# A change to a kernel

A Trainium2 kernel in raw Bass. Each change is traced through the code before it is run; then its result is given, and at the end why.

## The inputs

From the reference program:

~~~python
D_MODEL = 1024
BATCH = 1
SEQ = 1024
DEPTH = 1
MIX_W = D_MODEL
M_HEADS = 4
M_HEAD_DIM = MIX_W // (2 * M_HEADS)
M_W = M_HEADS * M_HEAD_DIM
M_CHUNK = 128
CONV_K = 5
N_GATE = 4 * M_HEADS
A_HEADS = 4
A_V_DIM = (MIX_W - M_W) // A_HEADS
A_NOPE = A_V_DIM
A_ROPE = A_NOPE // 2
A_W = A_HEADS * A_V_DIM
Q_LORA = 3 * D_MODEL // 8
KV_LORA = D_MODEL // 4
ROPE_BASE = 10000.0
Q_BLOCK = 128
N_GROUPS = 4
EXP_PER_GROUP = 8
N_EXPERTS = N_GROUPS * EXP_PER_GROUP
TOP_K = 2
D_EXPERT = D_MODEL // 2
MOE_BLOCK = 128
POS_OFFSET_MAX = 1024
LN_EPS = 1e-5
RMS_EPS = 1e-6
IN_SIZES = (M_W, M_W, M_W, M_W, N_GATE, Q_LORA, KV_LORA, A_ROPE)
N_IN = 4 * M_W + N_GATE + Q_LORA + KV_LORA + A_ROPE
kernel_name = 'hymba_mlstm_mla_hmoe_deepnorm_encoder'
_drawn_inputs = setup_inputs
def setup_inputs(seed: int = 0) -> dict:
    key = jax.random.key(seed)
    ks = iter(jax.random.split(key, 48))
    f32 = jnp.float32
    L, D = DEPTH, D_MODEL
    beta = (8.0 * DEPTH) ** -0.25
    def nrm(shape, scale):
        return scale * jax.random.normal(next(ks), shape, f32)
    x = nrm((BATCH, SEQ, D), 1.0)
    c = nrm((BATCH, D), 1.0)
    positions = (jnp.arange(SEQ, dtype=jnp.int32)[None, :]
                 + jax.random.randint(next(ks), (BATCH, 1), 0, POS_OFFSET_MAX, dtype=jnp.int32))
    fb = jnp.linspace(3.0, 6.0, M_HEADS, dtype=f32)
    zb = jnp.zeros((M_HEADS,), f32)
    gate_base = jnp.stack([zb, fb, zb, fb])
    return {
        'x': x,
        'c': c,
        'positions': positions,
        'w_ada': nrm((L, D, 6 * D), 0.5 * D ** -0.5),
        'b_ada': nrm((L, 6 * D), 0.02),
        'w_in': nrm((L, D, N_IN), D ** -0.5),
        'conv_w': nrm((L, CONV_K, 2 * M_W), CONV_K ** -0.5),
        'conv_b': nrm((L, 2 * M_W), 0.02),
        'gate_b': gate_base[None] + nrm((L, 4, M_HEADS), 0.1),
        'mh_norm_g': 1.0 + nrm((L, M_W), 0.02),
        'q_norm_g': 1.0 + nrm((L, Q_LORA), 0.02),
        'kv_norm_g': 1.0 + nrm((L, KV_LORA), 0.02),
        'w_uq': nrm((L, Q_LORA, A_HEADS * (A_NOPE + A_ROPE)), Q_LORA ** -0.5),
        'w_ukv': nrm((L, KV_LORA, A_HEADS * (A_NOPE + A_V_DIM)), KV_LORA ** -0.5),
        'attn_norm_g': 1.0 + nrm((L, A_W), 0.02),
        'w_out': nrm((L, MIX_W, D), beta * MIX_W ** -0.5),
        'ln1_g': 1.0 + nrm((L, D), 0.02),
        'ln1_b': nrm((L, D), 0.02),
        'w_rg': nrm((L, D, N_GROUPS), D ** -0.5),
        'b_rg': nrm((L, N_GROUPS), 0.01),
        'w_re': nrm((L, D, N_EXPERTS), D ** -0.5),
        'b_re': nrm((L, N_EXPERTS), 0.01),
        'w_gate': nrm((L, N_EXPERTS, D, D_EXPERT), D ** -0.5),
        'w_up': nrm((L, N_EXPERTS, D, D_EXPERT), D ** -0.5),
        'w_down': nrm((L, N_EXPERTS, D_EXPERT, D), beta * D_EXPERT ** -0.5),
        'ln2_g': 1.0 + nrm((L, D), 0.02),
        'ln2_b': nrm((L, D), 0.02),
    }
def setup_inputs(seed=0):
    import zlib
    import numpy as np
    out = dict(_drawn_inputs(seed))
    spreads = {}
    factors = {'conv_b': 8.0,
     'mh_norm_g': 22.0,
     'q_norm_g': 8.0,
     'kv_norm_g': 4.097,
     'attn_norm_g': 14.253,
     'b_rg': 8.0,
     'b_re': 5.828,
     'ln2_g': 7.73,
     'ln2_b': 7.83}
    for name, (base, spread) in spreads.items():
        noise = np.random.default_rng([zlib.crc32(name.encode()), seed]).standard_normal(out[name].shape)
        drawn = base * np.exp(spread * noise) if base else spread * noise
        out[name] = jnp.asarray(drawn.astype(out[name].dtype))
    for name, factor in factors.items():
        out[name] = (out[name] * factor).astype(out[name].dtype)
    return out
~~~

## The kernel

This version passes the check below. Parts that the changes do not touch are left out, as marked.

~~~python
from contextlib import ExitStack, contextmanager
import numpy as np
import concourse.bass as bass
from concourse import mybir
F32 = mybir.dt.float32
I32 = mybir.dt.int32
ALU = mybir.AluOpType
ACT = mybir.ActivationFunctionType
AX = mybir.AxisListType.X
P = 128
D = 1024
T = 1024
TT = T // P
KD = D // P
H = 4
HD = 128
QL, KVL, RO = 384, 256, 64
# ... lines 18 to 24 left out
QSCALE = HD ** -0.5
ASCALE = (HD + RO) ** -0.5
BIG = 1e30
EARLY = 2 * D // 512
# ... lines 29 to 36 left out
PC = 256
# ... lines 38 to 67 left out
        self.eng, self.sem, self.n, self.off = eng, sem, 0, 0
# ... lines 69 to 88 left out
class Kernel:
    def __init__(self, nc, ins, out):
        self.nc, self.i, self.out = nc, ins, out
        self.ctx = ExitStack()
        self.live = []
        self.scratch_dram()
    def sb(self, name, shape, dt=F32, ctx=None):
        return (ctx or self.ctx).enter_context(self.nc.sbuf_tensor(name, shape, dt))
    def sem(self, name):
        self.live.append(self.nc.alloc_semaphore(name=name))
        return self.live[-1]
    def clear_semaphores(self, kept=()):
        self.nc.clear_and_free_semaphores([s for s in self.live if not any(s is k for k in kept)])
        self.nc.all_engine_barrier()
        self.live = list(kept)
    def scratch_dram(self):
        d = lambda n, s, dt=F32: self.nc.dram_tensor(n, s, dt, kind="Internal").ap()
        self.u2d = d("u2_rows", (T, D))
        self.x1d = d("x1_rows", (T, D))
        self.ybuf = d("expert_rows", (2 * T, D))
        self.md = d("m_rows_by_head", (2, H, T))
        self.ad, self.bd = d("a_rows_by_head", (2 * H * T,)), d("log_f_sums", (2 * TT * H,))
    def build(self):
        nc = self.nc
        with self.ctx:
            self.ps = self.ctx.enter_context(nc.psum_tensor("ps", [P, 8, 512], F32))
            self.cst = self.sb("cst", [P, C_END])
            self.gate2 = self.sb("gate2", [P, D])
            self.lg = self.sb("logits", [P, TT, NG + E])
            self.br = self.sb("b_router", [P, NG + E])
            with ExitStack() as mix:
                self.mod = self.sb("mod", [P, 5, D], ctx=mix)
                self.rlat = self.sb("lat_rstd", [P, 2, TT], ctx=mix)
                self.tab = self.sb("sin_cos", [P, 2, TT, 32], ctx=mix)
                self.lat_g = self.sb("lat_g", [P, QL // P + KVL // P], ctx=mix)
                self.kr2 = self.sb("kr_rotated", [P, TT, 2, RO], ctx=mix)
                self.hm = self.sb("mlstm_rows", [P, TT, H * HD], ctx=mix)
                self.lat_in = self.sb("lat_in", [P, TT * (QL + KVL + RO)], ctx=mix)
                by_tile = lambda at, n: self.lat_in[:, TT * at:TT * (at + n)].rearrange("p (t n) -> p t n", t=TT)
                self.cq, self.ckv, self.kr = by_tile(0, QL), by_tile(QL, KVL), by_tile(QL + KVL, RO)
                self.gt = self.sb("gates", [P, TT, 16], ctx=mix)
                self.uT = self.sb("uT", [P, KD, T], ctx=mix)
                with ExitStack() as up:
                    self.vaug = self.sb("vaug", [P, TT, H, HD + 1], ctx=up)
                    with ExitStack() as first:
                        self.ca = self.sb("c_act", [P, KD], ctx=up)
                        self.wt = self.sb("w_in_tok", [P, KD, NTOK], ctx=first)
                        self.s_wqk = [self.sem(f"w_qk_loaded{j}") for j in range(2)]
                        self.w_qk = self.mod[:, 2:4, :].rearrange("p j (k n) -> p j k n", k=KD)
                        self.project_tokens()
                    self.qkT = self.sb("qkT", [P, 8, T], ctx=up)
                    self.project_channels(up)
                    self.mlstm(up)
                self.clear_semaphores(kept=[*self.s_gg, self.s_wkv])
                self.s_wo = self.sem("w_out_loaded")
                self.wo = self.uT[:]
                self.oa = self.lat_in[:, 0:TT * H * HD].rearrange("p (t n) -> p t n", t=TT)
                self.ag, self.ro, self.sqh = self.sb("attn_g", [P, H * HD], ctx=mix), self.sb("oa_rstd", [P, TT], ctx=mix), self.sb("oa_sq", [P, H * HD], ctx=mix)
                self.s_ag, self.s_osq, self.s_oms, self.s_ostd, self.s_oan = (self.sem(n) for n in (
# ... lines 148 to 154 stand in the diff
    def c(self, at, n=P, parts=P):
        return self.cst[0:parts, at:at + n]
    def keep_clocked(self, bank, n):
        for _ in range(n):
            self.nc.tensor.matmul(self.ps[:, bank, :], self.c(C_ID), self.cst[:, 0:512], start=True, stop=True)
    def project_tokens(self):
        nc, ps, cst, mod = self.nc, self.ps, self.cst, self.mod
        s_rest, s_const, s_c, s_cact, s_brow = self.sem("const_rest_loaded"), self.sem("const_loaded"), self.sem("c_loaded"), self.sem("c_activated"), self.sem("b_ada_loaded")
        s_w = [self.sem(f"w_ada_step{i}_loaded") for i in range(len(STEPS))]
        s_wt = [self.sem(f"w_in_step{i}_loaded") for i in range(len(STEPS))]
        s_mm, s_part, s_col, s_bcol, s_mod, s_um = (self.sem(n) for n in (
            "mod_partial", "mod_partial_copied", "mod_columns", "b_ada_turned", "mod_ready", "first_tiles_modulated"))
        s_x = [self.sem(f"x_loaded{j}") for j in range(2)]
        s_var, s_std, s_xn, s_tr = self.sem("var1_ready"), self.sem("std1_ready"), self.sem("x_tile_normed"), self.sem("x_tile_turned")
        s_ua, s_ud = self.sem("uT_low_chunks"), self.sem("uT_high_chunks")
        s_g = [self.sem(f"proj_group{g}") for g in range(4)]
        s_e = [self.sem(f"proj_evacuated{g}") for g in range(4)]
        s_v, s_one, s_zr = self.sem("proj_dve"), self.sem("ones_col"), self.sem("zero_row_ready")
        x_t = self.i["x"].rearrange("(t p) d -> t p d", p=P)
        w_ada = self.i["w_ada"].rearrange("(p k) n -> p k n", k=KD)
        w_t = self.i["w_in"].rearrange("(k p) n -> p k n", p=P)[:, :, 1024:]
        homes = (mod[:, 0:2, :].rearrange("p a d -> p (a d)"), self.lat_in[:], self.hm[:].rearrange("p t n -> p (t n)"),
                 self.vaug[:].rearrange("p t h e -> p (t h e)"), mod[:, 2:4, :].rearrange("p a d -> p (a d)"))
        w = [home[:, 0:KD * 2 * (k1 - k0) * P].rearrange("p (k j n) -> p k j n", k=KD, j=2) for home, (k0, k1) in zip(homes, STEPS)]
        ca, wt = self.ca, self.wt
        cols = [(0, 512), (512, 512), (1024, 400), (1424, 320)]
        first_cols = [(0, 512), (512, 512), (1024, 512), (1536, 208)]
        CKV2 = first_cols[2][1] - 16 - QL
        first_at = [[(2, 0), (3, 0), (4, 0), (5, 0)], [(0, 0), (1, 0), (6, 0), (5, 208)]]
        with ExitStack() as x, nc.Block() as block:
            cc = self.sb("c_cols", [P, KD], ctx=x)
            brow = self.sb("b_ada_rows", [32, P], ctx=x)
            part = mod[:, 4, :].rearrange("p (j n) -> p j n", j=2)
            modc = self.sb("mod_cols", [P, 2, KD], ctx=x)
            bc = self.sb("b_ada_cols", [P, 2, KD], ctx=x)
            xs = self.sb("x_tiles", [P, 2, D], ctx=x)
            xn = self.sb("x_normed_tiles", [P, 2, D], ctx=x)
            st = self.sb("st1", [P, 2, 6], ctx=x)
            mv = self.sb("mv1", [P, 2], ctx=x)
            ve = self.sb("ve1", [P, 2], ctx=x)
            one = self.sb("one1", [P, 1], ctx=x)
            zr = self.sb("zero_row", [1, 416], ctx=x)
            ident = self.c(C_ID)
            SH, SC = 0, 1
            @block.sync
            def _(sp):
# ... lines 201 to 218 left out
            def _(pool):
                nc.gpsimd.memset(zr[:], 0.0).then_inc(s_zr, 1)
                pool.wait_ge(s_mm, len(STEPS))
                nc.gpsimd.memset(self.vaug[:, :, :, HD:HD + 1], 1.0).then_inc(s_one, 1)
            @block.vector
            def _(dve):
# ... lines 225 to 256 left out
                def values(t, n, bank):
                    dve.wait_ge(s_g[0], n)
                    nc.vector.tensor_copy(self.vaug[:, t, :, 0:HD], ps[:, bank, :].rearrange("p (h d) -> p h d", h=H)).then_inc(s_e[0], 1)
# ... lines 260 to 292 left out
            def _(act):
# ... lines 294 to 324 left out
                def first_latents(t):
                    at = first_at[t][3][1]
                    nc.scalar.copy(self.ckv[:, t, CKV2:KVL], ps[:, 5, at:at + KVL - CKV2])
                    nc.scalar.copy(self.kr[:, t, :], ps[:, 5, at + KVL - CKV2:at + 208]).then_inc(s_e[3], 1)
# ... lines 329 to 355 left out
            def _(pe):
# ... lines 357 to 376 left out
                def first_products(k, t, groups):
                    for g in groups:
                        (c0, n), (bank, at) = first_cols[g], first_at[t][g]
                        mm = nc.tensor.matmul(ps[:, bank, at:at + n], self.uT[:, k, t * P:(t + 1) * P], wt[:, k, c0:c0 + n],
# ... lines 381 to 433 left out
    def project_channels(self, up):
# ... lines 435 to 462 left out
        with ExitStack() as x, nc.Block() as block:
# ... lines 464 to 481 left out
            mg = self.gate2[:, 0:H * HD]
# ... lines 483 to 487 left out
            rest = qkf[:, TT * (QL + KVL):].rearrange("p (a t n) -> p a t n", t=TT, n=32)
            ang, kk, tmp = rest[:, 0], rest[:, 1:3], rest[:, 3]
# ... lines 490 to 493 left out
            def _(sp):
# ... lines 495 to 526 left out
                for d in range(2):
                    at = d * (TT - 1) * P
                    sp.dma_start(self.mb0[:, d], self.md[d][:, at:at + P].partition_broadcast(P)).then_inc(self.s_mb[d][0], 16)
                sp.dma_start(self.w_late0, w_ada[:, :, EARLY * 512:EARLY * 512 + PC]).then_inc(self.s_lw[0], 16)
            @block.gpsimd
            def _(pool):
                nc.gpsimd.memset(step[:], 0.0).then_inc(s_zero, 1)
                pool.wait_ge(s_mg, 16)
                nc.gpsimd.tensor_tensor(self.hm[:], self.hm[:], mg.unsqueeze(1).to_broadcast([P, TT, H * HD]), ALU.mult).then_inc(s_gm, 1)
# ... lines 536 to 722 left out
    def mlstm(self, up):
        nc, ps = self.nc, self.ps
        N = ("mm", "w", "a", "sc", "kt", "p", "kw", "q", "o", "cm", "h", "cn")
        S = {n: [self.sem(f"ml_{n}{d}") for d in range(2)] for n in N}
# ... lines 727 to 736 left out
        with ExitStack() as x, nc.Block() as block:
# ... lines 738 to 740 left out
            cst8 = sb("Caug", [P, 2, H, HD + 1])
            den = sb("den", [P, 2, H])
            hn = HD + 1
# ... lines 744 to 751 left out
            def _(sp):
                def modulation(n):
                    if n > 1:
                        sp.wait_ge(s_lp, n - 1)
                    at = EARLY * 512 + n * PC
                    sp.dma_start(w_late[n % 2], w_ada[:, :, at:at + PC]).then_inc(s_lw[n % 2], 16)
# ... lines 758 to 762 left out
                def bias(r):
                    at = EARLY * 512 + r * D
                    sp.dma_start(late_rows[r], self.i["b_ada"][at:at + D].partition_broadcast(P)).then_inc(s_lb[r], 16)
# ... lines 766 to 905 left out
            def _(dve):
# ... lines 907 to 929 left out
                def rows(i, d):
# ... lines 931 to 934 left out
                    ch.link(v.scalar_tensor_tensor(out=den4, in0=po[:, :, :, HD:hn], scalar=-1.0, in1=em4, op0=ALU.mult, op1=ALU.max))
                    ch.link(v.tensor_tensor(den4, den4, po[:, :, :, HD:hn], ALU.max))
                    ch.link(v.reciprocal(den[:, d], den[:, d]))
                    v.tensor_tensor(self.hdir[:, d, c:c + 1, :].rearrange("p a (b h e) -> p (a b) h e", b=2, h=2),
                                    po[:, :, :, 0:HD], den4.to_broadcast([P, 2, 2, HD]), ALU.mult).then_inc(S["h"][d], 1)
# ... lines 940 to 972 left out
    def attention(self):
        with ExitStack() as at:
            self.latent_projections(at)
            self.attend()
    def latent_projections(self, at):
# ... lines 978 to 982 left out
        self.qnT = self.sb("qnT", [P, TT + 1, H, P], ctx=at)
        self.qrT = self.sb("qrT", [P, TT + 1, 2, P], ctx=at)
        self.knT = self.sb("knT", [P, H, T], ctx=at)
        self.krT = self.sb("krT", [P, T], ctx=at)
        self.va = self.sb("va", [P, TT, H * HD], ctx=at)
        s_cen, s_sq, s_var, s_std = (self.sem(n) for n in ("mln_centred", "mln_squared", "mln_var", "mln_std"))
        NL = QL // P + KVL // P
        with ExitStack() as x, nc.Block() as block:
            wq = self.sb("w_uq", [P, QL // P, H * (HD + RO)], ctx=x)[:]
            wkv = self.wkv
            sq = self.sb("mln_sq", [P, H, HD], ctx=x)[:]
# ... lines 994 to 996 left out
            bc = lambda ap: ap.unsqueeze(2).to_broadcast([P, H, HD])
# ... lines 998 to 1010 left out
            def _(dve):
# ... lines 1012 to 1036 left out
                def centred(t):
                    ch.link(v.tensor_tensor(hf(t), hf(t), hb(t), ALU.add))
                    ch.link(v.tensor_reduce(sm[:, 0], hf(t), AX, ALU.add))
                    ch.link(v.tensor_scalar_mul(sm[:, 0], sm[:, 0], 1.0 / HD))
                    v.tensor_tensor(hf(t), hf(t), bc(sm[:, 0]), ALU.subtract).then_inc(s_cen, 1)
                    dve.wait_ge(s_cen, t + 1)
                def variance(t):
                    dve.wait_ge(s_sq, t + 1)
                    ch.link(v.tensor_reduce(sm[:, 1], sq, AX, ALU.add))
                    v.tensor_scalar(sm[:, 1], sm[:, 1], 1.0 / HD, LN_EPS, ALU.mult, ALU.add).then_inc(s_var, 1)
# ... lines 1047 to 1107 left out
            def _(pe):
# ... lines 1109 to 1120 left out
                def products1(t, j):
# ... lines 1122 to 1131 left out
                    for k in range(nq):
                        m = m_.matmul(ps[:, 4, 0:H * RO], cT[:, j, k, :], wq[:, k, :].rearrange("p (h e) -> p h e", h=H)[:, :, HD:],
                                      start=k == 0, stop=k == nq - 1)
                    m.then_inc(s_qr, 1)
                def products2(t, j):
# ... lines 1137 to 1143 left out
                    for k in range(KVL // P):
                        m = m_.matmul(ps[:, 5, :], cT[:, j, nq + k, :], wkv[:, k, :].rearrange("p (h e) -> p h e", h=H)[:, :, HD:],
# ... lines 1146 to 1160 left out
    def attend(self):
# ... lines 1162 to 1164 left out
        with ExitStack() as x, nc.Block() as block:
# ... lines 1166 to 1174 left out
            def _(sp):
                sp.dma_start(self.wo[:], self.i["w_out"].rearrange("(k p) n -> p k n", p=P)).then_inc(self.s_wo, 16)
                sp.dma_start(self.ag[:], self.i["attn_norm_g"].partition_broadcast(P)).then_inc(self.s_ag, 16)
            @block.tensor
            def _(pe):
# ... lines 1180 to 1195 left out
                def out(n, h):
                    j = h % 2
                    pe.wait_ge(s_oe, n + 1)
                    for k in range(TT):
                        m = m_.matmul(ps[:, 6 + j, 0:HD], pT[:, j, k, :], self.va[:, k, h * HD:(h + 1) * HD], start=k == 0, stop=k == TT - 1)
# ... lines 1201 to 1220 left out
            def _(act):
# ... lines 1222 to 1245 left out
                a.activation(self.sqh[:], self.oa[:, 0, :], ACT.Square, accum_out=self.ro[:, 0:1]).then_inc(self.s_osq, 1)
                act.wait_ge(self.s_oms, 1)
                a.activation(self.ro[:, 0:1], self.ro[:, 0:1], ACT.Sqrt).then_inc(self.s_ostd, 1)
            @block.vector
            def _(dve):
                v = nc.vector
                ch = Chain(dve, s_v)
                dve.sem_inc(s_oe, 2)
                def maximum(j):
                    ch.link(v.tensor_reduce(mx[:, j:j + 1], ps[:, 2 * j:2 * j + 2, :].rearrange("p a b -> p (a b)"), AX, ALU.max))
                    v.tensor_scalar_mul(nm[:, j:j + 1], mx[:, j:j + 1], -ASCALE).then_inc(s_nm, 1)
                def turned(n):
                    dve.wait_ge(s_t, n + 1)
                    v.tensor_copy(pT[:, 0, 0:4, :], ps[:, 4, :].rearrange("p (k t) -> p k t", k=4)).then_inc(s_td, 1)
                def out(n, t, h):
                    j = h % 2
                    dve.wait_ge(s_o, n + 1)
                    v.tensor_scalar(self.oa[:, bass.ds(t, 1), h * HD:(h + 1) * HD], ps[:, 6 + j, 0:HD].unsqueeze(1), ri[:, j:j + 1], None,
                                    ALU.mult).then_inc(s_oe, 1)
                dve.wait_ge(s_S, 1)
                maximum(0)
                maximum(1)
                with dve.Fori(0, TT) as t:
                    ch.enter(t, 3 * 2)
                    for g in range(2):
                        n = t * H + 2 * g
                        turned(n)
                        dve.wait_ge(s_oe, n + 2)
                        dve.wait_ge(s_p, n + 2)
                        ch.link(v.reciprocal(ri[:], rs[:]))
                        dve.wait_ge(s_S, t * 2 + g + 2)
                        maximum(0)
                        maximum(1)
                        out(n, t, 2 * g)
                        out(n + 1, t, 2 * g + 1)
                    ch.leave(TT)
                dve.wait_ge(self.s_osq, 1)
                v.tensor_scalar(self.ro[:, 0:1], self.ro[:, 0:1], 1.0 / (H * HD), RMS_EPS, ALU.mult, ALU.add).then_inc(self.s_oms, 1)
                dve.wait_ge(self.s_ostd, 1)
                ch.link(v.reciprocal(self.ro[:, 0:1], self.ro[:, 0:1]))
                dve.wait_ge(self.s_ag, 16)
                v.scalar_tensor_tensor(out=self.oa[:, 0, :], in0=self.oa[:, 0, :], scalar=self.ro[:, 0:1], in1=self.ag[:],
                                       op0=ALU.mult, op1=ALU.mult).then_inc(self.s_oan, 1)
    def output_projection(self):
        nc, ps, mod = self.nc, self.ps, self.mod
        s_x, s_w, s_row, s_v = (self.sem(n) for n in ("x_all_loaded", "w_router_loaded", "ln1_rows_loaded", "op_dve"))
        s_osq, s_oms, s_ostd, s_oan = self.s_osq, self.s_oms, self.s_ostd, self.s_oan
# ... lines 1293 to 1301 stand in the diff
            wo = self.wo
            wr = sb("w_router", [P, KD, NG + E])
            ag, ro, sqh = self.ag, self.ro, self.sqh
            g1 = sb("ln1_g", [P, D])
            b1 = sb("ln1_b", [P, D])
            hT = sb("hT", [P, 2, KD, P])
            z = sb("z", [P, D])
            u2 = sb("u2", [P, 2, D])
            uT = sb("u2T", [P, KD, P])
            oc = sb("oc", [P, 1])
            st, mv, ve = sb("stB", [P, 2, 6]), sb("mvB", [P, 2]), sb("veB", [P, 2, 2])
            x1_t = self.x1d.rearrange("(t p) d -> t p d", p=P)
            u2_t = self.u2d.rearrange("(t p) d -> t p d", p=P)
            @block.sync
            def _(sp):
                sp.dma_start(x1[:], self.i["x"].rearrange("(t p) d -> p t d", p=P)).then_inc(s_x, 16)
                sp.dma_start(g1[:], self.i["ln1_g"].partition_broadcast(P)).then_inc(s_row, 16)
                sp.dma_start(b1[:], self.i["ln1_b"].partition_broadcast(P)).then_inc(s_row, 16)
                with nc.allow_non_contiguous_dma("narrow router weights"):
                    sp.dma_start(wr[:, :, 0:NG], self.i["w_rg"].rearrange("(p k) n -> p k n", p=P)).then_inc(s_w, 16)
                    sp.dma_start(wr[:, :, NG:], self.i["w_re"].rearrange("(p k) n -> p k n", p=P)).then_inc(s_w, 16)
                sp.dma_start(self.br[:, 0:NG], self.i["b_rg"].partition_broadcast(P)).then_inc(s_br, 16)
                sp.dma_start(self.br[:, NG:], self.i["b_re"].partition_broadcast(P)).then_inc(s_br, 16)
                for t in range(TT):
                    sp.wait_ge(s_x1, t + 1)
# ... lines 1327 to 1335 stand in the diff
                a = nc.scalar
                def squared(t):
                    if t > 0:
                        act.wait_ge(s_osq, t)
                    a.activation(sqh[:], self.oa[:, t, :], ACT.Square, accum_out=ro[:, t:t + 1]).then_inc(s_osq, 1)
                def turned(t):
                    for half in range(2):
                        act.wait_ge(s_ht, 2 * t + half + 1)
                        if t > 1:
                            act.wait_ge(s_y, 2 * (t - 1))
                        a.copy(hT[:, t % 2, 4 * half:4 * half + 4, :].rearrange("p k t -> p (k t)"), ps[:, half, :]).then_inc(s_hT, 1)
                def std1(t):
                    act.wait_ge(s_v1, t + 1)
                    a.activation(ve[:, 0, 1:2], ve[:, 0, 0:1], ACT.Sqrt).then_inc(s_s1, 1)
                def std2(t):
                    act.wait_ge(s_v2, t + 1)
                    a.activation(ve[:, 1, 1:2], ve[:, 1, 0:1], ACT.Sqrt).then_inc(s_s2, 1)
                def u2_turned(t):
                    for half in range(2):
                        act.wait_ge(s_ut, 2 * t + half + 1)
                        if t > 0:
                            act.wait_ge(s_l, t)
                        a.copy(uT[:, 4 * half:4 * half + 4].rearrange("p k t -> p (k t)"), ps[:, 4 + half, :]).then_inc(s_uT, 1)
                def logits(t):
                    act.wait_ge(s_l, t + 1)
                    a.copy(self.lg[:, t, :], ps[:, 6, 0:NG + E]).then_inc(s_le, 1)
                turned(0)
                for t in range(1, TT):
                    squared(t)
                act.wait_ge(s_oms, 2)
                a.activation(ro[:, 1:TT], ro[:, 1:TT], ACT.Sqrt).then_inc(s_ostd, 1)
                for t in range(TT):
                    if t + 1 < TT:
                        turned(t + 1)
                    if t > 1:
                        logits(t - 2)
                    if t > 0:
                        u2_turned(t - 1)
                    std1(t)
                    std2(t)
                logits(TT - 2)
                u2_turned(TT - 1)
                logits(TT - 1)
            @block.tensor
            def _(pe):
                m_ = nc.tensor
# ... lines 1382 to 1433 left out
            def _(dve):
                v = nc.vector
                ch = Chain(dve, s_v)
                def attn_rows(t0, t1, n):
                    dve.wait_ge(s_osq, t1)
                    v.tensor_scalar(ro[:, t0:t1], ro[:, t0:t1], 1.0 / (H * HD), RMS_EPS, ALU.mult, ALU.add).then_inc(s_oms, 1)
                    dve.wait_ge(s_ostd, n)
                    ch.link(v.reciprocal(ro[:, t0:t1], ro[:, t0:t1]))
                    for t in range(t0, t1):
                        v.scalar_tensor_tensor(out=self.oa[:, t, :], in0=self.oa[:, t, :], scalar=ro[:, t:t + 1], in1=ag[:], op0=ALU.mult, op1=ALU.mult).then_inc(s_oan, 1)
# ... lines 1444 to 1454 left out
                for t in range(TT):
# ... lines 1456 to 1466 left out
                    v.scalar_tensor_tensor(out=x1[:, t, :], in0=z[:], scalar=ve[:, 0, 1:2], in1=b1[:], op0=ALU.mult, op1=ALU.add).then_inc(s_x1, 1)
                    dve.wait_ge(s_x1, t + 1)
# ... lines 1469 to 1472 left out
                    if t > 1:
                        dve.wait_ge(s_ut, 2 * (t - 1))
                        dve.wait_ge(s_st[t % 2], 16 * (t // 2))
# ... lines 1476 to 1480 left out
    def experts(self):
        nc, ps, ctx = self.nc, self.ps, self.ctx
# ... lines 1483 to 1501 left out
        s_x1 = [self.sem(f"x1_loaded{t}") for t in range(TT)]
        s_y = [self.sem(f"pair_loaded{t}") for t in range(TT)]
        s_cv, s_var, s_std, s_o, s_st = (self.sem(n) for n in ("cb_dve", "varC", "stdC", "out_ready", "out_stored"))
# ... lines 1505 to 1507 left out
        with ExitStack() as x, nc.Block() as block:
# ... lines 1509 to 1514 left out
            sg, h = sb("silu_g", [P, FE]), sb("hid", [P, FE])
            hT = sb("hidT", [P, KF, P])
            ys = sb("y_slots", [P, D])
            xl = sb("light_x", [LC, D])
            xlT = sb("light_xT", [P, KD, LC])
            sgl, hl = sb("light_silu", [P, HF]), sb("light_hid", [P, HF])
            hlT = sb("light_hidT", [P, 2, 2 * LC])
            yl = sb("light_y", [P, Q])
            gate2q = sb("gate2_quarters", [P, Q])
            tbl = sb("block_table", [1, 7, NB], I32)
            first_e = sb("first_heavy", [1, 1], I32)
            smap = sb("slot_map", [P, NCOL], I32)
            tok, tokl = sb("block_tok", [P, NB], I32), sb("light_tok", [LC, NB], I32)
            asgl, asgq = sb("light_asg", [LC, NB], I32), sb("light_quarter_rows", [P, NB], I32)
            posi, low = (sb(n, [P, 2, TT], I32) for n in ("pos_i32", "pos_low"))
            ids = sb("ids", [P, 2, TT], I32)
            idf, lowf, colf = (sb(n, [P, 2, TT]) for n in ("id_less_oob", "slot_row", "slot_column"))
            at_row = [ys[:].rearrange("p (t q) -> p t q", t=TT), xT[:]]
            at_col = [buf[:, 0:TT * NCOL].rearrange("p (t c) -> p t c", t=TT) for buf in (sg, h)]
            gx = sb("g_work", [P, 3, TT, NG])
            gm, gs, gw = sb("g_max", [P, TT]), sb("g_sel", [P, TT]), sb("g_w", [P, TT])
            em, eq = sb("e_masked", [P, TT, E]), sb("e_eq", [P, TT, E])
            oh = sb("one_hot", [P, 2, TT, E])
            A = sb("assigned", [P, TT, E])
            mk = sb("e_top", [P, 2, TT])
            sel = sb("e_sel", [P, TT])
            eg = sb("e_gap", [P, TT])
            cnt, nbk, bend, bst = sb("cnt", [P, E]), sb("nbk", [P, E]), sb("bend", [P, E]), sb("bst", [P, E])
            ci = sb("cnt_i", [P, E], I32)
            zero = sb("zero_e", [P, E])
            hv, lt, lend = sb("is_heavy", [P, E]), sb("is_light", [P, E]), sb("light_end", [P, E])
            left, more, after = sb("experts_left", [P, E]), sb("has_next", [P, E]), sb("left_from", [P, E + 1])
            base = sb("slot_base", [P, E])
            pos = sb("pos", [P, 2, TT])
            cmp_ = sb("cmp", [P, 5, E])
            col = sb("table_cols", [P, 5])
            al, dg = sb("alpha_diag", [P, P]), sb("weight_diag", [P, 2, 2, P])
            st, mv, ve = sb("stC", [P, 2, 6]), sb("mvC", [P, 2]), sb("veC", [P, 2, 2])
            x1 = wg[:].rearrange("p a k f -> p (a k f)").rearrange("p (t d) -> p t d", t=TT)
            z = wd[:].rearrange("p a k d -> p (a k) d")
            pairs = [buf.rearrange("p (t k d) -> p t k d", k=2, d=D) for buf in (
                wu[:].rearrange("p a k f -> p (a k f)"), lwg[:].rearrange("p k f -> p (k f)"), lwu[:].rearrange("p k f -> p (k f)"))]
            yt = lambda t: pairs[0][:, t] if t < 4 else pairs[t // 2 - 1][:, t % 2]
            sums = lambda t, half: ps[:, SUM_BANKS[t % 4] + half, :]
            s_used = (s_G, s_U, s_Y)
            count = lambda eng: eng.value_load(tbl[0:1, 4, 0:1], min_val=1, max_val=NB - 1)
            entry = lambda eng, row, b, hi: eng.value_load(tbl[0:1, row, bass.ds(b, 1)], min_val=0, max_val=hi)
            @block.sync
# ... lines 1563 to 1568 stand in the diff
                    sp.dma_start(dst[:, 1], src[bass.ds(first, 1)].rearrange("a p k f -> p (a k) f")).then_inc(s_w[j], 16)
                sp.wait_ge(s_tbl, 7)
                n = count(sp)
                with turns(sp, n) as b:
                    le = entry(sp, 6, b, E - 1)
                    sp.wait_ge(s_lG, b + 1)
                    sp.wait_ge(s_xt, b + 1)
                    sp.dma_start(lwg[:], wg_d[bass.ds(le, 1)].rearrange("a p k f -> p (a k) f")).then_inc(s_lgu, 16)
                    sp.dma_start(lwu[:], wu_d[bass.ds(le, 1)].rearrange("a p k f -> p (a k) f")).then_inc(s_lgu, 16)
                    sp.wait_ge(s_lY, b + 1)
                    sp.dma_start(lwd[:], wd_d[bass.ds(le, 1)].rearrange("a p k f -> p (a k) f")).then_inc(s_ld, 16)
                    new = entry(sp, 3, b, 1)
                    with sp.If(new > 0):
                        e = entry(sp, 2, b, E - 1)
                        w = entry(sp, 1, b, E)
                        landed = entry(sp, 5, b, 16 * E + 16)
                        for j, (src, dst) in enumerate(((wg_d, wg), (wu_d, wu), (wd_d, wd))):
                            sp.wait_ge(s_w[j], landed)
                            sp.wait_ge(s_used[j], b + 1)
                            buf = (w + 2 * j + 1) % 2
                            sp.dma_start(dst[:, bass.ds(buf, 1)].rearrange("p a k f -> p (a k) f"),
                                         src[bass.ds(e, 1)].rearrange("a p k f -> p (a k) f")).then_inc(s_w[j], 16)
                sp.wait_ge(s_G, n + 1)
                for t in range(TT):
                    sp.dma_start(x1[:, t], self.x1d[t * P:(t + 1) * P, :]).then_inc(s_x1[t], 16)
                sp.wait_ge(s_yfree, n + 1)
                sp.wait_ge(s_lyfree, n + 1)
                for t in range(TT):
                    sp.dma_start(yt(t), yb[t]).then_inc(s_y[t], 16)
                for t in range(TT):
                    sp.wait_ge(s_o, t + 1)
                    sp.dma_start(self.out[t * P:(t + 1) * P, :], z[:, t]).then_inc(s_st, 16)
                sp.wait_ge(s_st, 16 * TT)
            @block.gpsimd
# ... lines 1603 to 1608 stand in the diff
                def gather(b):
                    g.indirect_dma_start(out=xg[:], out_offset=None, in_=self.u2d,
                                         in_offset=bass.IndirectOffsetOnAxis(ap=tok[:, b:b + 1], axis=0),
                                         bounds_check=tok_end, oob_is_err=False).then_inc(s_xg, 16)
                def gather_light(b):
                    g.indirect_dma_start(out=xl[:], out_offset=None, in_=self.u2d,
                                         in_offset=bass.IndirectOffsetOnAxis(ap=tokl[:, b:b + 1], axis=0),
                                         bounds_check=tok_end, oob_is_err=False).then_inc(s_lxg, 16)
                def scatter(b):
                    pool.wait_ge(s_lyd, b + 2)
                    g.indirect_dma_start(out=yq, out_offset=bass.IndirectOffsetOnAxis(ap=asgq[:, b:b + 1], axis=0),
                                         in_=yl[:], in_offset=None, bounds_check=quarter_end, oob_is_err=False).then_inc(s_lout, 16)
                    pool.wait_ge(s_yd, b + 2)
                    g.indirect_dma_start(out=self.ybuf, out_offset=bass.IndirectOffsetOnAxis(ap=smap[:, b:b + 1], axis=0),
                                         in_=ys[:], in_offset=None, bounds_check=asg_end, oob_is_err=False).then_inc(s_out, 16)
                    pool.wait_ge(s_lout, 16 * (b + 1))
                    pool.sem_inc(s_lyfree, 1)
                    pool.wait_ge(s_out, 16 * (b + 1))
                    pool.sem_inc(s_yfree, 1)
                pool.sem_inc(s_yfree, 1)
                pool.sem_inc(s_lyfree, 1)
                pool.wait_ge(s_x0, 2)
                pool.wait_ge(s_asg, 1)
                gather(0)
                pool.wait_ge(s_lasg, 9)
                gather_light(0)
                pool.wait_ge(s_tbl, 7)
                n = count(pool)
                for o in range(0, NB, GROUP):
                    with pool.If(n > o - 1):
                        for b in range(o, o + GROUP):
                            ahead = b + 1 if b + 1 < NB else b
                            with pool.If(n > b - 1):
                                pool.wait_ge(s_xt, b + 1)
                                gather(ahead)
                                pool.wait_ge(s_lxt, b + 1)
                                gather_light(ahead)
                                if b > 0:
                                    scatter(b - 1)
                pool.wait_ge(s_xg, n * 16 + 32)
                pool.wait_ge(s_lxg, n * 16 + 32)
            @block.tensor
            def _(pe):
                m_ = nc.tensor
                ident = self.c(C_ID)
                def turn():
# ... lines 1655 to 1748 left out
                def residual(t):
                    if t > 3:
                        pe.wait_ge(s_read, t - 3)
                    pe.wait_ge(s_x1[t], 16)
# ... lines 1753 to 1815 left out
            def _(dve):
# ... lines 1817 to 1833 left out
                for k in range(2):
                    lk(v.tensor_reduce(mk[:, k], em[:], AX, ALU.max))
                    lk(v.tensor_tensor(eq[:], em[:], b3(mk[:, k], E), ALU.is_equal))
                    lk(v.tensor_tensor(eq[:], eq[:], im32, ALU.mult))
                    lk(v.tensor_reduce(sel[:], eq[:], AX, ALU.min))
                    lk(v.tensor_tensor(oh[:, k], im32, b3(sel[:], E), ALU.is_equal))
                    if k == 0:
                        lk(v.scalar_tensor_tensor(out=em[:], in0=oh[:, 0], scalar=-100 * BIG, in1=em[:], op0=ALU.mult, op1=ALU.add))
                v.tensor_tensor(A[:], oh[:, 0], oh[:, 1], ALU.add).then_inc(s_A, 1)
                v.tensor_tensor(eg[:], mk[:, 1], mk[:, 0], ALU.subtract).then_inc(s_d2, 1)
                dve.wait_ge(s_ids, 1)
                lk(v.tensor_scalar_add(idf[:], ids[:], -float(OOB)))
                lk(v.memset(zero[:], 0.0))
                lk(v.memset(after[:, E:E + 1], 0.0))
                dve.wait_ge(s_rank, 1)
                lk(v.tensor_reduce(cnt[:], ps[:, 1, 0:TT * E].rearrange("p (t e) -> p e t", e=E), AX, ALU.add))
                lk(v.tensor_scalar(hv[:], cnt[:], LC + 0.5, None, ALU.is_gt))
                lk(v.tensor_tensor(left[:], self.c(C_IM99, E), hv[:], ALU.mult))
                lk(v.tensor_reduce(col[:, 0:1], left[:], AX, ALU.min))
                v.tensor_scalar_add(first_e[:], col[0:1, 0:1], 99.0).then_inc(s_first, 1)
                lk(v.tensor_scalar_add(ci[:], cnt[:], float(P - 1)))
                lk(v.tensor_scalar(ci[:], ci[:], 7, None, ALU.arith_shift_right))
                lk(v.tensor_scalar(lt[:], cnt[:], 0.5, None, ALU.is_gt))
                lk(v.tensor_tensor(lt[:], lt[:], hv[:], ALU.subtract))
                lk(v.tensor_copy(nbk[:], ci[:]))
                lk(v.tensor_tensor(nbk[:], nbk[:], hv[:], ALU.mult))
                lk(v.tensor_tensor_scan(bend[:], nbk[:], zero[:], 0.0, ALU.add, ALU.add))
                lk(v.tensor_tensor_scan(lend[:], lt[:], zero[:], 0.0, ALU.add, ALU.add))
                lk(v.tensor_tensor(bst[:], bend[:], nbk[:], ALU.subtract))
                lk(v.tensor_tensor(lt[:], lend[:], lt[:], ALU.subtract))
                lk(v.tensor_scalar(lt[:], lt[:], float(LC), float(LB), ALU.mult, ALU.add))
                lk(v.scalar_tensor_tensor(out=base[:], in0=bst[:], scalar=float(P), in1=lt[:], op0=ALU.mult, op1=ALU.subtract))
                lk(v.tensor_tensor(base[:], base[:], hv[:], ALU.mult))
                lk(v.tensor_tensor(base[:], base[:], lt[:], ALU.add))
                dve.wait_ge(s_rank, 2)
                lk(v.tensor_tensor(em[:], ps[:, 0, 0:TT * E].rearrange("p (t e) -> p t e", e=E), base[:].unsqueeze(1).to_broadcast([P, TT, E]), ALU.add))
                for k in range(2):
                    lk(v.tensor_tensor(oh[:, k], oh[:, k], em[:], ALU.mult))
                    lk(v.tensor_reduce(pos[:, k], oh[:, k], AX, ALU.add))
                lk(v.tensor_copy(posi[:], pos[:]))
                lk(v.tensor_scalar(low[:], posi[:], P - 1, None, ALU.bitwise_and))
                lk(v.tensor_scalar(posi[:], posi[:], 7, None, ALU.arith_shift_right))
                lk(v.tensor_copy(lowf[:], low[:]))
                lk(v.tensor_copy(colf[:], posi[:]))
                def one_hots(k):
                    iota = lambda n: self.c(C_IOTA, n).unsqueeze(1).to_broadcast([P, TT, n])
                    lk(v.tensor_tensor(at_col[k], iota(NCOL), b3(colf[:, k], NCOL), ALU.is_equal))
# ... lines 1881 to 1886 stand in the diff
                lk(v.tensor_scalar(left[:], self.c(C_IM99, E), -1.0, float(E - 99), ALU.mult, ALU.add))
                lk(v.tensor_tensor(left[:], left[:], hv[:], ALU.mult))
                lk(v.tensor_tensor_scan(after[:, 0:E][:, ::-1], zero[:], left[:][:, ::-1], 0.0, ALU.add, ALU.max))
                lk(v.scalar_tensor_tensor(out=more[:], in0=after[:, 1:E + 1], scalar=0.5, in1=hv[:], op0=ALU.is_gt, op1=ALU.mult))
                lk(v.tensor_scalar(left[:], after[:, 1:E + 1], -1.0, float(E), ALU.mult, ALU.add))
                lk(v.tensor_scalar(cmp_[:, 0], bend[:], pcol, None, ALU.is_le))
                lk(v.tensor_scalar(cmp_[:, 1], lend[:], pcol, None, ALU.is_le))
                lk(v.scalar_tensor_tensor(out=cmp_[:, 2], in0=bst[:], scalar=pcol, in1=hv[:], op0=ALU.is_le, op1=ALU.mult))
                lk(v.scalar_tensor_tensor(out=cmp_[:, 3], in0=bst[:], scalar=pcol, in1=more[:], op0=ALU.is_equal, op1=ALU.mult))
                lk(v.tensor_tensor(cmp_[:, 4], cmp_[:, 3], left[:], ALU.mult))
                lk(v.tensor_reduce(col[:], cmp_[:], AX, ALU.add))
                v.tensor_scalar_min(col[:, 0:2], col[:, 0:2], float(E - 1)).then_inc(s_cols, 1)
                dve.wait_ge(s_e, 1)
                lk(v.tensor_reduce(gw[:], gx[:, 1], AX, ALU.add))
                lk(v.reciprocal(gw[:], gw[:]))
                dve.wait_ge(s_e2, 1)
                lk(v.tensor_scalar_add(sel[:], eg[:], 1.0))
                lk(v.reciprocal(sel[:], sel[:]))
                lk(v.tensor_tensor(self.wts[:, 0], sel[:], gw[:], ALU.mult))
                lk(v.tensor_tensor(self.wts[:, 1], eg[:], self.wts[:, 0], ALU.mult))
                dve.wait_ge(s_map, 1)
                lk(v.tensor_scalar_add(smap[:], ps[:, 3, 0:NCOL], float(OOB)))
                v.tensor_scalar(tok[:], smap[:, 0:NB], 1, None, ALU.arith_shift_right).then_inc(s_asg, 1)
                asgl4 = asgl[:].rearrange("p (c q) -> p c q", q=4)
                for q in range(4):
                    v.tensor_copy(asgl4[:, :, q], smap[q * LC:(q + 1) * LC, NB:]).then_inc(s_lasg, 1)
                dve.wait_ge(s_lasg, 4)
                v.tensor_scalar(tokl[:], asgl[:], 1, None, ALU.arith_shift_right).then_inc(s_lasg, 1)
                for q in range(4):
                    v.tensor_scalar(asgq[q * LC:(q + 1) * LC, :], asgl[:], 4.0, float(q), ALU.mult, ALU.add).then_inc(s_lasg, 1)
                dve.wait_ge(s_rows, 1)
                row = lambda j: ps[0:1, 2, j * NB:(j + 1) * NB]
                for at, j in ((0, 0), (6, 1), (1, 2), (3, 3), (2, 4)):
                    v.tensor_copy(tbl[:, at], row(j)).then_inc(s_tbl, 1)
                v.tensor_scalar(tbl[:, 5], row(2), 16.0, 16.0, ALU.mult, ALU.add).then_inc(s_tbl, 1)
                v.tensor_tensor(tbl[:, 4, 0:1], bend[0:1, E - 1:E], lend[0:1, E - 1:E], ALU.max).then_inc(s_tbl, 1)
                dve.wait_ge(s_tbl, 7)
                n = count(dve)
                for s in (s_h, s_yd, s_lh, s_lyd):
                    dve.sem_inc(s, 1)
                for q in range(4):
                    v.tensor_copy(gate2q[q * LC:(q + 1) * LC, :], self.gate2[q * LC:(q + 1) * LC, q * Q:(q + 1) * Q]).then_inc(s_gq, 1)
                dve.wait_ge(s_gq, 4)
                with turns(dve, n) as b:
                    dve.wait_ge(s_U, b + 2)
# ... lines 1932 to 1979 left out
~~~

## The check

Each version is built for the chip and then run in the instruction-level simulator with its race detector on. The run must end, and the outputs must be finite and agree with the reference within bounds. A version can fail by a data race, a semaphore race, a deadlock, NaN or inf, wrong values, a read of memory that it has not written, or a refusal by the build. The simulator fills memory that was never written with NaN and refuses most reads of bytes that still belong to an earlier tile.

## Change 1, to the kernel above

~~~diff
--- before.py
+++ after.py
@@ -148,7 +148,6 @@
                     "attn_g_loaded", "oa_squared", "oa_var", "oa_std", "oa_normed"))
                 self.attention()
                 self.output_projection()
-            self.clear_semaphores()
             self.s_again = self.sem("ln2_rows_loaded")
             self.g2, self.b2 = self.sb("ln2_g", [P, D]), self.sb("ln2_b", [P, D])
             self.experts()
@@ -1293,9 +1292,10 @@
         s_ht, s_hT, s_y, s_ye = (self.sem(n) for n in ("h_half_turned", "hT_half_ready", "y_half_product", "y_half_read"))
         s_v1, s_s1, s_v2, s_s2, s_u, s_ut, s_uT, s_l, s_le = (self.sem(n) for n in (
             "varA", "stdA", "varB", "stdB", "u2_ready", "u2_turned", "u2T_ready", "logits_product", "logits_copied"))
-        s_st = [self.sem(f"u2_stored{j}") for j in range(2)]
+        s_st = self.s_u2st = [self.sem(f"u2_stored{j}") for j in range(2)]
         s_br = self.sem("b_router_loaded")
-        s_x1, s_x1st = self.sem("x1_ready"), self.sem("x1_stored")
+        s_x1 = self.sem("x1_ready")
+        s_x1st = self.s_x1st = self.sem("x1_stored")
         with ExitStack() as x, nc.Block() as block:
             sb = lambda n, s: self.sb(n, s, ctx=x)
             x1 = sb("x1", [P, TT, D])
@@ -1327,9 +1327,6 @@
                     sp.dma_start(x1_t[t], x1[:, t, :]).then_inc(s_x1st, 16)
                     sp.wait_ge(s_u, 2 * t + 2)
                     sp.dma_start(u2_t[t], u2[:, t % 2, :]).then_inc(s_st[t % 2], 16)
-                for j in range(2):
-                    sp.wait_ge(s_st[j], 16 * TT // 2)
-                sp.wait_ge(s_x1st, 16 * TT)
                 sp.wait_ge(s_br, 32)
             @block.scalar
             def _(act):
@@ -1563,6 +1560,7 @@
             def _(sp):
                 sp.dma_start(self.g2[:], self.i["ln2_g"].partition_broadcast(P)).then_inc(self.s_again, 16)
                 sp.dma_start(self.b2[:], self.i["ln2_b"].partition_broadcast(P)).then_inc(self.s_again, 16)
+                sp.wait_ge(self.s_x1st, 16 * TT)
                 sp.wait_ge(s_first, 1)
                 first = sp.value_load(first_e[0:1, 0:1], min_val=0, max_val=E - 1)
                 for j, (src, dst) in enumerate(((wg_d, wg), (wu_d, wu), (wd_d, wd))):
@@ -1603,6 +1601,8 @@
             def _(pool):
                 g = nc.gpsimd
                 g.iota(ids[:], pattern=[[1, 2], [2 * P, TT]], base=0, channel_multiplier=2).then_inc(s_ids, 1)
+                for j in range(2):
+                    pool.wait_ge(self.s_u2st[j], 16 * TT // 2)
                 g.memset(xg[:], 0.0).then_inc(s_x0, 1)
                 g.memset(xl[:], 0.0).then_inc(s_x0, 1)
                 tok_end, asg_end, quarter_end = pool.to_reg(T - 1), pool.to_reg(2 * T - 1), pool.to_reg(8 * T - 1)
@@ -1881,6 +1881,8 @@
                     lk(v.tensor_tensor(at_col[k], at_col[k], b3(idf[:, k], NCOL), ALU.mult))
                     v.tensor_tensor(at_row[k], iota(P), b3(lowf[:, k], P), ALU.is_equal).then_inc(s_hot, 1)
                 one_hots(0)
+                for j in range(2):
+                    dve.wait_ge(self.s_u2st[j], 16 * TT // 2)
                 one_hots(1)
                 dve.wait_ge(s_first, 1)
                 pcol = self.c(C_PCOL, 1)
~~~

### Trace

1. The hunks, in order.
- `build`: the `self.clear_semaphores()` before the experts goes, and its `all_engine_barrier` with it.
- `output_projection`: `s_st` and `s_x1st` also become `self.s_u2st` and `self.s_x1st`.
- SP tail there: the waits for both `s_st[j]` (64 each) and for `s_x1st` (128) go; `s_br` stays.
- Experts SP: wait `s_x1st` 128 before `s_first`.
- Experts Pool: wait both `s_u2st` at 64 after the iota and before the memsets.
- Experts DVE: the same two waits, between `one_hots(0)` and `one_hots(1)`.

2. Do the counts fit? Each of 8 tiles adds 16 to `s_x1st`, giving 128. `s_st[0]` gets t = 0, 2, 4, 6 and `s_st[1]` gets t = 1, 3, 5, 7, so 64 each. `16 * TT // 2` is 64. Nothing clears them now, so late waits see final values and cannot hang.

3. Can the semaphores run out or collide? The printed allocations after the kept ones look below the 256 on the core, of which some are reserved, though several lists are left out. No repeated name shows in the printed lines.

4. DRAM ordering. Gathers read `self.u2d` after Pool's own waits for 64 and 64. `self.x1d` is read by SP after its wait for 128. Full counts mean the data has landed. Both close.

5. SBUF reuse is the harder part. At the end of the projection block, the last stores may still be reading `x1[:, 7]` and `u2[:, 0]`, `u2[:, 1]`. DVE's last wait for a store in that block, at t=7, is `s_st[1]` at 48, so the store of t=7 is not covered. Those buffers are released with `x`, and the experts reuse their bytes. Offsets below start after `b_router`, in bytes per partition, assuming stacked allocation rounded to 32.

6. Old layout. `mod` 20480, `rlat` 64, `tab` 2048, `lat_g` 32, `kr2` 4096, `hm` 16384, `lat_in` 22528, `gt` 512, `uT` 32768: 98912. With `ag` 2048, `ro` 32, `sqh` 2048: 103040. Then `x1` is 103040..135808, `wr` to 136960, `g1` and `b1` to 145152, `hT` to 153344, `z` to 157440, and `u2` 157440..165632. Its second half starts at 161536.

7. New layout. `g2`, `b2` take 8192. Declarations of the weight buffers, `xg` and `xT` are left out, but their views give sizes: `wg`, `wu`, `wd` 32768 each, and `lwg`, `lwu`, `lwd` 16384 each. That ends at 155648, plus 64 if `self.wts` comes first. With `xg` and `xT` of 4096 each before the printed `sg, h`, `sg` begins near 163904. Its 2048 bytes end near 165952. `ys` lies further up, near 170048.

8. Does `x1` close? Its bytes fall in `wd`, `lwg` and `lwu`. SP writes them by DMA after `sp.wait_ge(self.s_x1st, 16 * TT)`. Closed by that line.

9. Does `u2` close? `xg` is first written by Pool after its waits. `xT` serves as `at_row[1]`, written in `one_hots(1)` after DVE's waits. Both are closed.

10. What of `sg`? `at_col` is built from `(sg, h)`, so `one_hots(0)` writes `at_col[0]` in `sg[:, 0:TT * NCOL]`, from about 163904. The store of tile 7 reads `u2[:, 1]`, 161536..165632. The ranges meet, and `one_hots(0)` stands ahead of the new DVE waits.

11. Could another wait order it? DVE before that point waits for `s_ids`, which the iota increments before Pool waits, and for `s_rank`, whose PE lines are left out but which rests on `s_A`. SP's new wait concerns `s_x1st` only, and no printed DVE wait follows it. A block boundary lines up engines, while the Trainium skill's DMA page gives only the completion semaphore as proof that a DMA is done. Nothing printed orders this pair.

12. Remaining: `h` starts near 165952, above `u2`. Routing temporaries such as `gx`, `em`, `oh` lie higher still. The last `u2` store is probably finished in time, so values would be right; the fault is the missing order, which the race detector reports.

13. Weighing: semaphore values, DRAM order, `x1`, `xg` and `xT` close. The `sg` write in `one_hots(0)` against the last `u2` store does not, given the reconstructed layout. The unseen declarations leave doubt: about 1.8 KB more ahead of `sg` would separate them. The forecast is a data race.

Verdict before the run: it fails with a data race (chance of passing: 40 in 100).

### Result

The version failed with a data race.

~~~text
RaceCondition: Single-core race (core 0)
WRITE(silu_g) without proper synchronization with prior op READ(u2) that updates u2_stored1 to 64, but this WRITE only waited on u2_stored1 >= 48 since its last clear or decrement (1 increments before that are not counted). The prior op is SDMA packets on HWDGE queue of SP (qSPDynamicHW) engines 0,1,2,3,4,5,6,7,8,9,10,11,12,13,14,15 (#112 on engine 0).
Prior Instruction I-4021 :  SP DMACopy wait:S[u2_ready]>=16 out=[dt.float32@u2_rows_set+917504:[[1024, 128], [1, 1024]]] in=[dt.float32@u2_set+1024:[[2048, 128], [1, 1024]]] queue=qSPDynamicHW mode=Copy oob_is_err=True cce_op=AluOpType.bypass single_packet=False ant_dge_precooked=True  update:S[u2_stored1]+=16
Current Instruction I-6679 : DVE TensorTensor wait:S[rt_dve]>=50 out=[dt.float32@silu_g_set:[[512, 128], [1, 480]]] in=[dt.float32@cst_set+1856:[[1985, 128], [0, 8], [1, 60]], dt.float32@slot_column_set:[[16, 128], [1, 8], [0, 60]]] op=AluOpType.is_equal  update:S[rt_dve]++1
~~~

## Trying a fix

Step 10 found it: WRITE(silu_g), I-6679, is the first operation of `one_hots(0)`. READ(u2), I-4021, is the t = 7 store that brings `u2_stored1` to 64; DVE has waited only for 48. The repair needs DVE's 64 waits before this write.

~~~diff
--- before.py
+++ after.py
@@ -1881,7 +1881,7 @@
                     lk(v.tensor_tensor(at_col[k], at_col[k], b3(idf[:, k], NCOL), ALU.mult))
                     v.tensor_tensor(at_row[k], iota(P), b3(lowf[:, k], P), ALU.is_equal).then_inc(s_hot, 1)
-                one_hots(0)
                 for j in range(2):
                     dve.wait_ge(self.s_u2st[j], 16 * TT // 2)
+                one_hots(0)
                 one_hots(1)
                 dve.wait_ge(s_first, 1)
~~~

DVE now waits for 64 on both store semaphores before it writes `sg` or `xT`, so both `u2` slots are free. The counts are unchanged, and the stores were issued in the previous block, so no cycle arises. Pool and SP keep their own waits. The remaining risk is a left-out writer whose buffer meets `u2` or `x1`, perhaps hidden behind this first report; the reconstructed layout puts the earlier routing temporaries higher. Chance of passing: 88 in 100.

The patched version passed the check.

The run confirms that waiting for the full counts before `one_hots(0)` cures the race and that the check finds no other fault behind it; the patched version was not run on a chip. It gives up the overlap of `one_hots(0)` with the last stores. By the reconstructed layout, only the `self.s_u2st[1]` wait is needed that early. The forecast's view of left-out writers leaned on that reconstruction.

## Why change 1 failed

The deciding rule is the one on the Trainium skill's DMA page: of a DMA's own completion count only the full value shows that it has landed, so a wait for less, here 48, does not by itself order an engine's write to its source. Before the change, the SP tail's `sp.wait_ge(s_st[j], 16 * TT // 2)` held the projection block open until then.

On a chip nothing orders the pair either. An overlap would store wrong rows to `u2d`, but the long routing chain before the write makes it improbable; not run.

The trace in hindsight. The forecast was right, and for the reported cause. Step 10 decided it, with the count of step 5 and the missing order of step 11.

Recounted, the sums of step 6 hold. Step 12's "values would be right" is a guess; no run shows it.

Step 13's "about 1.8 KB more ahead of `sg`" is a fair rounding: from 163904 to 165632 is 1728 bytes, and without the 64 bytes for `self.wts` it is 1792.

Step 7 rested on left-out declarations for `self.wts` and for the order of the buffers; the printed uses support the sizes of `lwd`, `xg` and `xT`. Step 3 rested on unseen semaphore lists. The first result settles that `sg` meets `u2[:, 1]` and that the build accepts the version; the exact offsets stay unconfirmed. The patched version's pass bears out that the waits stood one call too late.

To carry over. When a completion wait at the end of a block moves past the release of its buffers, lay out the next block's bytes over the source of the DMA in flight. Then check that every engine's first write to those bytes is ordered after that DMA's read of them, as by a wait for the full count, either its own or another engine's that it is ordered behind.
